# A change to a kernel

A Trainium2 kernel in Tile. Each change is traced through the code before it is run; then its result is given, and at the end why.

## The inputs

From the reference program:

~~~python
D_MODEL = 1024
BATCH = 1
SEQ = 256
DEPTH = 2
D_FF = 2816
NORM_EPS = 1e-6
NSA_HEADS = 8
NSA_KV_HEADS = 2
NSA_GROUP = NSA_HEADS // NSA_KV_HEADS
NSA_HEAD_DIM = 64
CMP_BLOCK = 32
CMP_STRIDE = 16
SEL_BLOCK = 64
SEL_TOPK = 16
WINDOW = 512
Q_BLOCK = 128
ROPE_THETA = 10000.0
FORCE_SCORE = 1e4
SSD_HEADS = 16
SSD_HEAD_DIM = 64
SSD_D_INNER = SSD_HEADS * SSD_HEAD_DIM
SSD_GROUPS = 2
SSD_STATE = 128
SSD_CONV = 4
SSD_CHUNK = 128
SSD_NORM_EPS = 1e-5
RWKV_HEAD_DIM = 64
RWKV_HEADS = D_MODEL // RWKV_HEAD_DIM
DECAY_LORA = 64
AAA_LORA = 64
GATE_LORA = 160
RWKV_GN_EPS = 64e-5
N_EVEN = (DEPTH + 1) // 2
N_ODD = DEPTH // 2
NSA_Q_W = NSA_HEADS * NSA_HEAD_DIM
NSA_KV_W = NSA_KV_HEADS * NSA_HEAD_DIM
SSD_XBC = SSD_D_INNER + 2 * SSD_GROUPS * SSD_STATE
IN_SPLITS = (NSA_Q_W, NSA_KV_W, NSA_KV_W, NSA_KV_W, NSA_KV_W, NSA_KV_W, NSA_KV_W,
             NSA_HEADS * 3, SSD_D_INNER, SSD_XBC, SSD_HEADS)
IN_WIDTH = sum(IN_SPLITS)
MIX_OUT_WIDTH = NSA_Q_W + SSD_D_INNER
~~~

The reference program's inputs, by name, type and shape:

~~~text
x: float32 [1, 256, 1024]
norm_gains: float32 [2, 6, 1024]
ffn1_w_gate: float32 [2, 1024, 2816]
ffn1_w_up: float32 [2, 1024, 2816]
ffn1_w_down: float32 [2, 2816, 1024]
ffn2_w_gate: float32 [2, 1024, 2816]
ffn2_w_up: float32 [2, 1024, 2816]
ffn2_w_down: float32 [2, 2816, 1024]
ab_w_in: float32 [1, 1024, 3880]
a_cmp_pe_k: float32 [1, 32, 64]
a_cmp_w1_k: float32 [1, 2048, 64]
a_cmp_w2_k: float32 [1, 64, 64]
a_cmp_pe_v: float32 [1, 32, 64]
a_cmp_w1_v: float32 [1, 2048, 64]
a_cmp_w2_v: float32 [1, 64, 64]
b_conv_w: float32 [1, 4, 1, 1536]
b_conv_b: float32 [1, 1536]
b_dt_bias: float32 [1, 16]
b_a_log: float32 [1, 16]
b_d_skip: float32 [1, 16]
b_norm_w: float32 [1, 1024]
ab_w_out: float32 [1, 1536, 1024]
c_mu: float32 [1, 6, 1024]
c_w_r: float32 [1, 1024, 1024]
c_w_k: float32 [1, 1024, 1024]
c_w_v: float32 [1, 1024, 1024]
c_w_o: float32 [1, 1024, 1024]
c_w0: float32 [1, 1024]
c_w1: float32 [1, 1024, 64]
c_w2: float32 [1, 64, 1024]
c_a0: float32 [1, 1024]
c_a1: float32 [1, 1024, 64]
c_a2: float32 [1, 64, 1024]
c_g1: float32 [1, 1024, 160]
c_g2: float32 [1, 160, 1024]
c_k_k: float32 [1, 1024]
c_k_a: float32 [1, 1024]
c_r_k: float32 [1, 16, 64]
c_ln_g: float32 [1, 1024]
c_ln_b: float32 [1, 1024]
~~~

## The kernel

This version passes the check below. Parts that the changes do not touch are left out, as marked.

~~~python
from contextlib import ExitStack, contextmanager
import numpy as np
import concourse.bass as bass
import concourse.tile as tile
from concourse import mybir
from concourse._compat import with_exitstack
from concourse.masks import make_identity
F32 = mybir.dt.float32
F32R = mybir.dt.float32r
I32 = mybir.dt.int32
AF = mybir.ActivationFunctionType
ALU = mybir.AluOpType
PSUM = bass.MemoryType.PSUM
P = 128
S = 256
D = 1024
FF = 2816
KD = D // P
NT = S // P
RING = 4
RINGX = 6
# ... lines 22 to 33 left out
def _mix0_units():
    w = ("ab_w_in", 0)
    qc = Q_COLS
    kc, vc, ks, vs, kw, vw, gl, z, xbc, dt = 512, 640, 768, 896, 1024, 1152, 1280, 1304, 2328, 3864
    kv = [(o, o + 128) for o in (kc, ks, kw, vc)]
    gcols = [(gl + 3 * (4 * v + g) + b, gl + 3 * (4 * v + g) + b + 1) for b in range(3) for g in range(4) for v in range(2)]
    rest = [(vs, vs + 128), (vw, vw + 128)] + gcols + [(dt, dt + 16)]
# ... lines 41 to 47 left out
def _weight_units():
    a, b, c, o = _mix0_units()
    sq = lambda n: [((n, 0), k, 1, [(0, D)]) for k in range(KD)]
# ... lines 51 to 63 left out
def _unit_array(inputs, unit):
# ... lines 65 to 67 left out
    src, k0, kt, cols = unit
# ... lines 69 to 74 left out
    return np.concatenate(parts, axis=2)
def _unit_cols(unit):
    if len(unit) == 3:
        return 1, D
    src, k0, kt, cols = unit
    n = len(src) if isinstance(src[0], tuple) else 1
    return kt, n * sum(hi - lo for lo, hi in cols)
class _Trunk:
    def __init__(self, ctx, tc, x, wst, rows, pv, tabs, cw, lw, out):
        self.tc, self.nc = tc, tc.nc
        self.x, self.wst, self.rows, self.out = x, wst, rows, out
        self.pv, self.tabs, self.cw, self.lw = pv, tabs, cw, lw
# ... lines 87 to 90 left out
        self.rings = []
        self.sm = pool("sm", 4)
        self.xp = pool("xp", 4)
        self.ringa = pool("ringa", RING)
        self.ident = self.cp.tile([P, P], F32, name="ident")
# ... lines 96 to 99 left out
    def unit(self, unit):
# ... lines 101 to 106 left out
        ring = self.rings[self.count % len(self.rings)]
# ... lines 108 to 118 left out
    def row(self, i, n=D, tag="grow", bufs=2, pool=None):
        t = (pool or self.wk).tile([P, n], F32, name="grow", tag=tag, bufs=bufs)
        self.nc.sync.dma_start(t, self.rows[i, :n].partition_broadcast(P))
        return t
    def rsqrt(self, ss, n, scale, eps):
        nc = self.nc
        h = self.sm.tile([P, n], F32, name="rs_h", tag=f"rs_h{n}")
        y = self.sm.tile([P, n], F32, name="rs_y", tag=f"rs_y{n}")
        a = self.sm.tile([P, n], F32, name="rs_a", tag=f"rs_a{n}")
        src = ss[0]
        if len(ss) == 2:
            nc.vector.tensor_add(h, ss[0], ss[1])
            src = h
        nc.vector.tensor_scalar(h, src, 0.5 * scale, 0.5 * eps, op0=ALU.mult, op1=ALU.add)
        nc.vector.tensor_scalar(y.bitcast(I32), h.bitcast(I32), -0.5, float(0x5F3759DF - 0x400000 - 0x80000000),
                                op0=ALU.mult, op1=ALU.add)
        for _ in range(3):
            if n == 1:
                nc.vector.scalar_tensor_tensor(a, y, h, y, op0=ALU.mult, op1=ALU.mult)
            else:
                nc.vector.tensor_mul(a, y, y)
# ... lines 140 to 145 stand in the diff
        for i, s in enumerate(src):
            junk = self.wk.tile([P, 512], F32, name="junk", tag="junk", bufs=1)
            nc.scalar.activation(junk, s, AF.Square, accum_out=st[:, i:i + 1])
        return [st[:, 0:1], st[:, 1:2]]
    def prenorm(self, t, grow, kind):
        nc = self.nc
        xs = self.xs[t]
        halves = [slice(512 * h, 512 * h + 512) for h in range(2)]
        stats = lambda: self.rsqrt(self.sumsq([xs[:, sl] for sl in halves]), 1, 1.0 / D, 1e-6)
        r = None if kind == "ffn" else stats()
        if t == 0 and kind == "plain":
            self.hT = self.xp.tile([P, KD, S + 1], F32, name="hT", tag="x8")
            nc.gpsimd.memset(self.hT[:, :, 0:1], 0.0)
        elif t == 0:
            self.xt = [self.xp.tile([P, KD, S], F32R, name=n, tag="x8") for n in ("xth", "xtl")]
        ts = slice(P * t, P * t + P)
        for h, sl in enumerate(halves):
            xn = self.wk.tile([P, 512], F32, name="xn", tag="w2k", bufs=3)
            if kind == "ffn":
                nc.vector.tensor_mul(xn, xs[:, sl], grow[:, sl])
            else:
                nc.vector.scalar_tensor_tensor(xn, xs[:, sl], r, grow[:, sl], op0=ALU.mult, op1=ALU.mult)
            if kind == "plain":
                tp = self.tpp.tile([P, 4, P], F32, name="tp", tag="tp")
# ... lines 170 to 180 left out
        tp = self.tpp.tile([P, 4, P], F32, name="tp", tag="tp")
# ... lines 182 to 199 left out
    def lagged(self, units, work, lag):
        pend = []
        for i, u in enumerate(units):
            w = self.unit(u)
            work(0, i, w)
            pend.append((i, w))
            if len(pend) > lag:
                work(1, *pend.pop(0))
        return lambda: [work(1, *p) for p in pend]
    def ffn(self, units, gpost, xt, last, kind=None, after=None):
        nc, tc = self.nc, self.tc
        st = {}
        hth = {}
        htl = {}
        def chunk_end(t, c, gate, up, n):
# ... lines 215 to 222 left out
            tp = self.tpp.tile([P, 4, P], F32, name="tp", tag="tp")
            for j in range(nj):
                nc.tensor.transpose(tp[:, j, :], sg[:, P * j:P * j + P], self.ident)
            ts = slice(P * t, P * t + P)
            nc.scalar.copy(hth[c][:, :nj, ts], tp[:, :nj, :])
            nc.vector.tensor_sub(htl[c][:, :nj, ts], tp[:, :nj, :], hth[c][:, :nj, ts].bitcast(F32))
        def work(t, i, w):
            wh, wl = w
            xh, xl, _ = xt[t]
            ts = slice(P * t, P * t + P)
            if i < 44:
                c, ph = (i // 8, i % 8) if i < 40 else (5, i - 40)
                m, h = ph // 4, ph % 4
                if h == 0:
                    st[t, m] = self.acc.tile([P, 512], F32, name="acc", tag="acc")
# ... lines 238 to 245 left out
            else:
                ft = i - 44
                if ft == 0:
                    for h in range(2):
                        st[t, "y", h] = self.acc.tile([P, 512], F32, name="acc", tag="acc")
# ... lines 251 to 254 left out
        with self.psum(6, 0), self.ring(RINGX), tc.tile_pool(name="hp", bufs=1, reuse_waits="tile") as hp, self.work_pool():
            if xt is None:
                g = self.row(0)
                xt = [self.prenorm(t, g, "ffn") for t in range(NT)]
            grow_post = self.row(gpost)
            rest = self.lagged(units, work, RING + RINGX - 2)
            return self.finish(lambda t: [st[t, "y", 0], st[t, "y", 1]], rest, grow_post, True, last, kind, after)
    def finish(self, y, rest, grow_post, half, last, kind=None, after=None):
        nc = self.nc
        grow = None if last is None else self.row(last)
        nxt = []
        for t in range(NT):
            if t == 1:
                rest()
            self.postnorm(t, y(t), grow_post, half)
            if last is None:
                nc.sync.dma_start(self.out[P * t:P * t + P, :], self.xs[t])
            else:
                nxt.append(self.prenorm(t, grow, kind))
                if after:
                    after(t)
        return nxt
    def work_pool(self):
        return self.set_pool("wk", self.tc.tile_pool(name="wk", bufs=2, reuse_waits="tile"))
    @contextmanager
    def set_pool(self, name, pool):
        with pool as p:
# ... lines 282 to 292 stand in the diff
    @contextmanager
    def psum(self, acc, fill):
        tc = self.tc
        with tc.tile_pool(name="acc", bufs=acc, space=PSUM, reuse_waits="tile") as self.acc, tc.tile_pool(name="tpp", bufs=2, space=PSUM, reuse_waits="tile") as self.tpp:
            if fill:
                with tc.tile_pool(name="fill", bufs=fill, space=PSUM, reuse_waits="tile") as self.fill:
                    yield
            else:
                yield
    def mix0(self, ph, gpost, xt, last):
        nc, tc = self.nc, self.tc
        f2 = lambda a: a.rearrange("p a b -> p (a b)")
# ... lines 305 to 317 stand in the diff
        tabs = mx.tile([P, 956], F32, name="tabs")
        nc.sync.dma_start(tabs, self.tabs[:, 0:956])
        pv = mx.tile([P, 108], F32, name="pv")
        nc.sync.dma_start(pv, self.pv[:, 0:108])
        small = mx.tile([P, 32], F32, name="small")
        nc.sync.dma_start(small, self.rows[12, :32].partition_broadcast(P))
        rope = lambda t, k: tabs[:, 192 * t + 96 * k:192 * t + 96 * k + 96]
# ... lines 325 to 341 stand in the diff
            v = src.rearrange("p (h c d) -> p h c d", c=2, d=32)
            cb = tb[:, None, 0:32].to_broadcast([P, 2 * n, 32])
            r = b4([64 * n], "rp")
            nc.vector.tensor_mul(dst.rearrange("p (h d) -> p h d", d=32), src.rearrange("p (h d) -> p h d", d=32), cb)
            rv = r.rearrange("p (h c d) -> p h c d", c=2, d=32)
            for c in range(2):
                nc.vector.tensor_mul(rv[:, :, c, :], v[:, :, 1 - c, :],
                                     tb[:, None, 32 + 32 * c:64 + 32 * c].to_broadcast([P, n, 32]))
            nc.vector.tensor_add(dst, dst, r)
        def qkv_end(t, c, a):
            ts = slice(P * t, P * t + P)
            if c == 0:
                q = b4([512], "q")
                do_rope(t, 0, a, 8, q)
                tp = tpt()
                for j in range(4):
                    nc.tensor.transpose(tp[:, j, :], q[:, P * j:P * j + P], self.ident)
                nc.scalar.copy(qT[:, :, ts], tp)
            elif c == 1:
                k = b4([384], "k")
                do_rope(t, 1, a[:, 0:384], 6, k)
                d = b4([4, 2, 64], "d")
# ... lines 364 to 369 left out
                for j in range(4):
                    nc.tensor.transpose(tp[:, j, :], d[:, j].rearrange("p a b -> p (a b)"), self.ident)
                nc.scalar.copy(cst[0:64, :, ts], tp[0:64])
                if t == 0:
                    nc.scalar.copy(cst[64:128, :, 0:127], tp[64:128, :, 1:128])
                else:
                    nc.scalar.copy(cst[64:128, :, 127:255], tp[64:128])
                tp = tpt()
                for j in range(2):
                    nc.tensor.transpose(tp[:, j, :], k[:, P * (j + 1):P * (j + 2)], self.ident)
                for v in range(2):
                    vs = slice(64 * v, 64 * v + 64)
                    nc.scalar.copy(kTz[vs, v, :, ts], tp[vs, 0:2, :])
            else:
                nc.scalar.copy(vtok[:, t, :], a[:, 0:256])
                nc.scalar.copy(gl[:, t, :], a[:, 256:280])
                nc.vector.tensor_add(dtr[:, t, :], a[:, 280:296], small[:, 0:16])
        def work_a(t, i, w):
            wh, wl = w
            xh, xl, _ = xt[t]
            c, h = i // 4, i % 4
            n = wh.shape[2]
            if h == 0:
                st[t] = acc()
            for k in range(2):
                kk = 2 * h + k
# ... lines 396 to 407 stand in the diff
            a = self.fill.tile([P, S], F32, name="fill", tag="fill")
# ... lines 409 to 430 stand in the diff
            nc.gpsimd.memset(kcz, 0.0)
            for s in range(2):
                hid_ps = acc()[0:64]
                w1 = cwp[:, 1024 * s:1024 * s + 1024].rearrange("p (j e) -> p j e", e=64)
                for j in range(16):
                    r = cst[:, 2 * s:2 * s + 2, 2 * j:2 * j + 225:16]
# ... lines 437 to 446 stand in the diff
                        nc.tensor.matmul(ps[64 * v:64 * v + 64, 0:15], w2[0:64], hid[0:64, v, :], start=True, stop=True)
                    else:
                        for i in range(v, 4, 2):
                            nc.tensor.matmul(ps[32 * i:32 * i + 15, 64 * v:64 * v + 64], hid[64:128, v, :], w2[64:128],
                                             start=True, stop=True)
                for v in range(2):
                    if s == 0:
                        nc.vector.tensor_copy(kcz[64 * v:64 * v + 64, v, :], ps[64 * v:64 * v + 64, 0:15])
# ... lines 455 to 490 stand in the diff
                sv = [s[:, i, :] for i in range(4)]
            else:
                sv = []
                for v in range(2):
                    s = acc((2, S))
                    nc.tensor.matmul(s, qT[:, g, ts], kTz[:, v], start=True, stop=True)
                    sv += [s[:, b, :] for b in range(2)]
            pr = b4([4, ns], "pr")
            sm = self.sm.tile([P, 4, 4], F32, name="s4", tag="s4")
            for i in range(4):
                nc.vector.tensor_tensor_reduce(pr[:, i, :], sv[i], cmask[:, 256 - ns:256], 1.0, -3e38,
                                               op0=ALU.add, op1=ALU.max, accum_out=sm[:, 0, i:i + 1])
            nc.vector.tensor_scalar(sm[:, 1, :], sm[:, 0, :], -1.0, None, op0=ALU.mult)
            for i in range(4):
                nc.scalar.activation(pr[:, i, :], pr[:, i, :], AF.Exp, bias=sm[:, 1, i:i + 1], accum_out=sm[:, 2, i:i + 1])
            nc.vector.reciprocal(sm[:, 3, :], sm[:, 2, :])
# ... lines 507 to 513 stand in the diff
                tp = tpt()
                for i in range(4):
                    nc.tensor.transpose(tp[:, i, :], prf[:, P * (4 * h + i):P * (4 * h + i) + P], self.ident)
                (nc.vector.tensor_copy if h else nc.scalar.copy)(pT[:, 4 * h:4 * h + 4, :], tp)
            op = acc()
            for v in range(2):
                vs = slice(64 * v, 64 * v + 64)
                for b in range(2):
                    for blk in range(nb):
# ... lines 523 to 593 stand in the diff
                                 dst_[:, 8 * g:8 * g + 8, None].to_broadcast([P, 8, 64]))
# ... lines 595 to 664 stand in the diff
    def mix(self, i, t, tmp):
        nc = self.nc
        X = self.xp.tile([P, 2, KD, P], F32R, name="mix", tag="x8")
        for hf in range(2):
            m = tmp([4, P], "mixt")
            for k in range(4):
                kk = 4 * hf + k
                nc.scalar.activation(m[:, k, :], self.hT[:, kk, 1 + P * t:1 + P * t + P], AF.Copy, scale=self.mu[:, 1, 8 * i + kk:8 * i + kk + 1])
            for k in range(4):
                kk = 4 * hf + k
                nc.vector.scalar_tensor_tensor(m[:, k, :], self.hT[:, kk, P * t:P * t + P], self.mu[:, 0, 8 * i + kk:8 * i + kk + 1], m[:, k, :],
                                               op0=ALU.mult, op1=ALU.add)
            ks = slice(4 * hf, 4 * hf + 4)
            nc.scalar.copy(X[:, 0, ks], m)
            nc.vector.tensor_sub(X[:, 1, ks], m, X[:, 0, ks].bitcast(F32))
        return X
    def mix1_start(self, t):
        self.mixk[t] = self.mix(2, t, lambda s, n: self.wk.tile([P] + s, F32, name=n, tag="w2k", bufs=3))
    def tscale(self, src, dst, scale):
        nc = self.nc
        for h in range(2):
            tp = self.tpp.tile([P, 4, P], F32, name="tp", tag="tp")
            for j in range(4):
                nc.tensor.transpose(tp[:, j, :], src[:, 512 * h + P * j:512 * h + P * j + P], self.ident)
            nc.vector.tensor_mul(dst[:, 4 * h:4 * h + 4, :], tp, scale[:, 4 * h:4 * h + 4, :])
    def mix1(self, ph, gpost, last):
# ... lines 691 to 695 left out
        f2 = lambda a: a.rearrange("p a b -> p (a b)")
        keep = ExitStack()
        keep.enter_context(self.psum(6, 0))
        self.rings = [self.ringa]
        kp = keep.enter_context(tc.tile_pool(name="kp", bufs=1, reuse_waits="tile"))
        slot = lambda shape, name: kp.tile([P] + shape, F32, name=name, tag="s", bufs=SLOTS)
        srow = lambda i: self.row(i, pool=kp, tag="s", bufs=SLOTS)
        acc = lambda shape=(512,): self.acc.tile([P] + list(shape), F32, name="acc", tag="acc")
# ... lines 704 to 715 left out
        mp = r1.enter_context(tc.tile_pool(name="mp", bufs=1, reuse_waits="tile"))
# ... lines 717 to 721 left out
        def proj_a(name, i, evac, first=None):
            st = {}
            X = first or {}
# ... lines 725 to 747 left out
        for j, i in enumerate((1, 4)):
            for t in range(NT):
                X = self.mix(i, t, mt)
# ... lines 751 to 759 left out
        for t in range(NT):
# ... lines 761 to 782 left out
            kk, sq = slot([D], "kk"), slot([D], "sq")
# ... lines 784 to 855 left out
        for t in range(NT):
            X = self.mix(5, t, mt)
# ... lines 858 to 863 left out
            tp = self.tpp.tile([P, 4, P], F32, name="tp", tag="tp")
# ... lines 865 to 879 left out
        cw = r2.enter_context(tc.tile_pool(name="cw", bufs=2, reuse_waits="tile"))
        big = lambda name: self.xp.tile([P, 4, 4, P], F32, name=name, tag="x8")
        oTh, oTl = [self.xp.tile([P, KD, S], F32R, name=n, tag="x8") for n in ("oTh", "oTl")]
# ... lines 883 to 911 left out
        for src, d in ((gaT[0], gtk), (beT[0], btk)):
            for h in range(2):
                tp = self.tpp.tile([P, 4, P], F32, name="tp", tag="tp")
# ... lines 915 to 917 left out
        def quarter(c, half):
# ... lines 919 to 933 left out
            xp = acc()
# ... lines 935 to 945 left out
            yp = acc()
# ... lines 947 to 952 left out
            if c == 0:
# ... lines 954 to 959 left out
                ms = slice(4 * half, 4 * half + 4)
# ... lines 961 to 965 left out
            sq = cw.tile([P, 512], F32, name="sq", tag="sq", bufs=1)
# ... lines 967 to 979 left out
        with self.psum(6, 0), self.ring(RINGX), self.work_pool():
            st = {}
            grow_post = self.row(gpost)
            def work_o(t, i, w):
# ... lines 984 to 989 left out
            rest = self.lagged(ph["m1o"], work_o, RING + RINGX - 2)
            return self.finish(lambda t: st[t], rest, grow_post, False, last, "ffn")
    def run(self):
# ... lines 993 to 1000 left out
        ph = _weight_units()
# ... lines 1002 to 1010 left out
def _arrays(inputs):
# ... lines 1012 to 1018 left out
    pv = np.concatenate([
# ... lines 1020 to 1026 left out
    ], axis=1)
# ... lines 1028 to 1035 left out
def _tables():
# ... lines 1037 to 1043 left out
        for scale in (f(0.125), f(1)):
# ... lines 1045 to 1049 left out
    smask = np.where(low.T, f(0), neg)
    triu = low.T.astype(f)
    cm = [(16 * np.arange(15)[None, :] + 31 <= (i + P * t)[:, None]) for t in range(NT)]
    cadd = [np.where(m, f(0), neg) for m in cm]
    cmul = [m.astype(f) for m in cm]
# ... lines 1055 to 1078 left out
~~~

## The check

Each version is built for the chip and then run in the instruction-level simulator with its race detector on. The run must end, and the outputs must be finite and agree with the reference within bounds. A version can fail by a data race, a semaphore race, a deadlock, NaN or inf, wrong values, a read of memory that it has not written, or a refusal by the build. The simulator fills memory that was never written with NaN and refuses most reads of bytes that still belong to an earlier tile. Tile gives a tile its slot at its first write; tiles of one tag take their slots in the order in which the code first writes them, while other ready work may be reordered; a deadlock over slots is found when the kernel is built. The race detector takes semaphore waits and drains, with what follows from them, as order. Queue order serves between TensorE's matmuls and transposes, except in the row-tile case below; on another engine it does not order a compute instruction's write after an earlier compute instruction's read, whatever the distance. It also counts as data races, when nothing orders them, two engines on one PSUM bank and 32-partition quadrant, reads included; two matmuls from different row tiles of one tiling mode into one bank and quadrant; and two Pool instructions in which different Q7 cores both read or both write the same 16 partitions, the cores being counted from each operand's start partition. A wait on an engine's compute instruction covers its earlier compute instructions. Most reads of SBUF or PSUM bytes last written under another tensor's name are refused, padding included.

## Change 1, to the kernel above

~~~diff
--- before.py
+++ after.py
@@ -140,6 +140,9 @@
                 nc.vector.tensor_mul(a, a, h)
             nc.vector.scalar_tensor_tensor(y, a, -1.5, y, op0=ALU.add, op1=ALU.mult)
         return y
+    def sigmoid(self, dst, src):
+        self.nc.scalar.activation(dst, src, AF.Tanh, scale=0.5)
+        self.nc.scalar.activation(dst, dst, AF.Copy, scale=0.5, bias=0.5)
     def sumsq(self, src):
         nc = self.nc
         st = self.sm.tile([P, 2], F32, name="st", tag="st")
@@ -282,11 +285,11 @@
             setattr(self, name, p)
             yield
     @contextmanager
-    def ring(self, extra):
+    def ring(self, extra, **kw):
         with ExitStack() as es:
             self.rings = [self.ringa]
             if extra:
-                b = es.enter_context(self.tc.tile_pool(name="ringb", bufs=extra, reuse_waits="tile"))
+                b = es.enter_context(self.tc.tile_pool(name="ringb", bufs=extra, reuse_waits="tile", **kw))
                 self.rings = [self.ringa, b] * RING + [b] * (extra - RING)
             yield
             self.rings = [self.ringa]
@@ -305,13 +308,11 @@
         f3 = lambda a: a.rearrange("p a b c -> p (a b c)")
         es = ExitStack()
         es.enter_context(self.psum(4, 2))
-        self.rings = [self.ringa]
-        mx = es.enter_context(tc.tile_pool(name="mx", bufs=1, reuse_waits="tile"))
-        tmp = ExitStack()
-        mw = tmp.enter_context(tc.tile_pool(name="mw", bufs=2, reuse_waits="tile"))
-        b4 = lambda shape, name: mw.tile([P] + shape, F32, name=name, tag="b4", bufs=5)
-        t2 = lambda shape, name: mw.tile([P] + shape, F32, name=name, tag="t2", bufs=4)
-        t1 = lambda shape, name: mw.tile([P] + shape, F32, name=name, tag="t1", bufs=4)
+        pool = lambda stack, name, **kw: stack.enter_context(tc.tile_pool(name=name, bufs=1, reuse_waits="tile", **kw))
+        mx = pool(es, "mx")
+        sa = ExitStack()
+        ma = pool(sa, "ma", side="right")
+        b4 = lambda shape, name: ma.tile([P] + shape, F32, name=name, tag="b4", bufs=6)
         acc = lambda shape=(512,): self.acc.tile([P] + list(shape), F32, name="acc", tag="acc")
         tpt = lambda: self.tpp.tile([P, 4, P], F32, name="tp", tag="tp")
         st = {}
@@ -325,17 +326,23 @@
         o = 384
         cmask, smask, triu = tabs[:, o:o + 256], tabs[:, o + 256:o + 384], tabs[:, o + 384:o + 512]
         o += 512
-        cadd = [tabs[:, o + 15 * t:o + 15 * t + 15] for t in range(NT)]
-        cmul = [tabs[:, o + 30 + 15 * t:o + 45 + 15 * t] for t in range(NT)]
-        convw = pv[:, 0:48].rearrange("p (m i) -> p m i", i=4)
-        convb, dskip, normw = pv[:, 48:60], pv[:, 60:68], pv[:, 68:76]
+        cadd = tabs[:, o:o + 30].rearrange("p (t c) -> p t c", t=NT)
+        cmul = tabs[:, o + 30:o + 60].rearrange("p (t c) -> p t c", t=NT)
+        conv = mx.tile([P, 60], F32, name="conv")
+        nc.vector.tensor_scalar(conv, pv[:, 0:60], 0.5, None, op0=ALU.mult)
+        convw, convb = conv[:, 0:48].rearrange("p (m i) -> p m i", i=4), conv[:, 48:60]
+        dskip, normw = pv[:, 60:68], pv[:, 68:76]
         pe = [pv[:, 76:92], pv[:, 92:108]]
-        qT = mx.tile([P, 4, S], F32, name="qT")
-        kTz = mx.tile([P, 2, 2, S], F32, name="kTz")
-        vtok = mx.tile([P, NT, 256], F32, name="vtok")
-        cst = mx.tile([P, 4, S], F32, name="cst")
+        identr = mx.tile([P, P], F32R, name="identr")
+        nc.vector.tensor_copy(identr, self.ident)
+        smaskr = mx.tile([P, P], F32R, name="smaskr")
+        nc.vector.tensor_copy(smaskr, smask)
         gl = mx.tile([P, NT, 24], F32, name="gl")
         dtr = mx.tile([P, NT, 16], F32, name="dtr")
+        qT = ma.tile([P, 4, S], F32, name="qT")
+        kTz = ma.tile([P, 2, 2, S], F32, name="kTz")
+        vtok = ma.tile([P, NT, 256], F32, name="vtok")
+        cst = ma.tile([P, 4, S], F32, name="cst")
         nc.gpsimd.memset(kTz, 0.0)
         def do_rope(t, k, src, n, dst):
             tb = rope(t, k)
@@ -396,12 +403,13 @@
                 self.mm3(st[t][:, :n], xh[:, kk, :], xl[:, kk, :], wh[:, k, :], wl[:, k, :], kk == 0, kk == 7)
             if h == 3:
                 qkv_end(t, c, st[t])
-        self.lagged(ph["m0a"], work_a, RING - 1)()
-        oTh = mx.tile([P, 4, S], F32R, name="oTh")
-        oTl = mx.tile([P, 4, S], F32R, name="oTl")
-        xsT = mx.tile([P, 8, S], F32, name="xsT")
-        bcT = mx.tile([P, 4, S], F32, name="bcT")
-        zsT = mx.tile([P, 8, S], F32, name="zsT")
+        with self.ring(RINGX):
+            self.lagged(ph["m0a"], work_a, RING + RINGX - 2)()
+        mb = pool(es, "mb")
+        oTh = mb.tile([P, 4, S], F32R, name="oTh")
+        oTl = mb.tile([P, 4, S], F32R, name="oTl")
+        xsT = mb.tile([P, 8, S], F32, name="xsT")
+        bcT = mb.tile([P, 4, S], F32, name="bcT")
         xh2, xl2 = self.xt
         def proj_b(unit):
             wh, wl = self.unit(unit)
@@ -409,22 +417,27 @@
             for k in range(8):
                 self.mm3(a, wh[:, k, :], wl[:, k, :], xh2[:, k, :], xl2[:, k, :], k == 0, k == 7)
             return a
-        def do_xbc(i, unit):
-            a = proj_b(unit)
+        def do_xbc(i):
+            a = proj_b(ph["m0x"][i])
             m = [8, 9, 10, 11, 0, 1, 2, 3, 4, 5, 6, 7][i]
-            xp = mw.tile([P, S + 3], F32, name="xp", tag="xpad")
-            nc.gpsimd.memset(xp[:, 0:3], 0.0)
-            nc.scalar.copy(xp[:, 3:], a)
             c = xsT[:, m, :] if m < 8 else bcT[:, m - 8, :]
-            nc.vector.tensor_scalar(c, xp[:, 0:S], convw[:, m, 0:1], convb[:, m:m + 1], op0=ALU.mult, op1=ALU.add)
-            for i in range(1, 4):
-                nc.vector.scalar_tensor_tensor(c, xp[:, i:i + S], convw[:, m, i:i + 1], c, op0=ALU.mult, op1=ALU.add)
-        cwp = mx.tile([P, 2048 + 64], F32, name="cwp", tag="xd8")
+            nc.scalar.activation(c, a, AF.Identity, scale=convw[:, m, 3:4], bias=convb[:, m:m + 1])
+            for d in range(1, 4):
+                nc.vector.scalar_tensor_tensor(c[:, d:], a[:, 0:S - d], convw[:, m, 3 - d:4 - d], c[:, d:], op0=ALU.mult, op1=ALU.add)
+            th = mx.tile([P, S], F32, name="th", tag="th", bufs=2)
+            nc.scalar.activation(th, c, AF.Tanh)
+            nc.vector.scalar_tensor_tensor(c, th, 1.0, c, op0=ALU.add, op1=ALU.mult)
+        def do_z(i):
+            a = proj_b(ph["m0z"][i])
+            th = mx.tile([P, S], F32, name="th", tag="th", bufs=2)
+            nc.scalar.activation(th, a, AF.Tanh, scale=0.5)
+            nc.vector.scalar_tensor_tensor(zsT[:, i, :], th, 1.0, a, op0=ALU.add, op1=ALU.mult)
+        cwp = ma.tile([P, 2048 + 64], F32, name="cwp")
         nc.sync.dma_start(cwp, self.cw)
-        kcz = mx.tile([P, 2, 15], F32, name="kcz")
-        vrep = mx.tile([P, 4, 64], F32, name="vrep")
-        gates = mx.tile([P, NT, 24], F32, name="gates")
-        nc.scalar.activation(gates, gl, AF.Sigmoid)
+        kcz = ma.tile([P, 2, 15], F32, name="kcz")
+        vrep = ma.tile([P, 4, 64], F32, name="vrep")
+        gates = ma.tile([P, NT, 24], F32, name="gates")
+        self.sigmoid(gates, gl)
         def compress():
             w2 = cwp[:, 2048:2112]
             nc.gpsimd.memset(vrep, 0.0)
@@ -437,10 +450,15 @@
                     nc.tensor.matmul(hid_ps[:, 0:30], w1[:, j, :], r, start=j == 0, stop=j == 15)
                 for j in range(16):
                     nc.tensor.matmul(hid_ps[:, 32:33], w1[:, j, :], pe[s][:, j:j + 1], start=j == 0, stop=j == 15)
-                bias = self.sm.tile([64, 1], F32, name="cb", tag="cb")
-                nc.vector.tensor_copy(bias, hid_ps[:, 32:33])
-                hid = t1([2, 15], "hid")
-                nc.scalar.activation(f2(hid)[64 * s:64 * s + 64], hid_ps[:, 0:30], AF.Silu, bias=bias)
+                bias = self.sm.tile([64, 2], F32, name="cb", tag="cb")
+                nc.vector.tensor_copy(bias[:, 0:1], hid_ps[:, 32:33])
+                nc.vector.tensor_scalar(bias[:, 1:2], bias[:, 0:1], 0.5, None, op0=ALU.mult)
+                hid = ma.tile([P, 2, 15], F32, name="hid", tag="hid", bufs=2)
+                hv = f2(hid)[64 * s:64 * s + 64]
+                ht = ma.tile([64, 2, 30], F32, name="ht", tag="ht", bufs=2)
+                nc.scalar.activation(ht[:, 0, :], hid_ps[:, 0:30], AF.Tanh, scale=0.5, bias=bias[:, 1:2])
+                nc.scalar.activation(ht[:, 1, :], hid_ps[:, 0:30], AF.Identity, scale=0.5, bias=bias[:, 1:2])
+                nc.vector.scalar_tensor_tensor(hv, ht[:, 0, :], 1.0, ht[:, 1, :], op0=ALU.add, op1=ALU.mult)
                 ps = acc()
                 for v in range(2):
                     if s == 0:
@@ -455,36 +473,36 @@
                     else:
                         for i in range(v, 4, 2):
                             nc.vector.tensor_copy(vrep[32 * i:32 * i + 15, i, :], ps[32 * i:32 * i + 15, 64 * v:64 * v + 64])
-        compress()
-        def attend_cmp(t):
-            ts = slice(P * t, P * t + P)
-            pc = t1([8, 32], "pc")
+        pcT = [ma.tile([P, 2, P], F32, name=f"pcT{t}") for t in range(NT)]
+        def attend_cmp():
+            pc = ma.tile([P, NT, 8, 32], F32, name="pc")
             nc.gpsimd.memset(pc, 0.0)
-            sc = acc((4, 2, 16))
-            for g in range(4):
-                nc.tensor.matmul(sc[:, g, :, 0:15], qT[:, g, ts], kcz, start=True, stop=True)
-            sb = t1([8, 15], "scb")
-            c8 = self.sm.tile([P, 4, 8], F32, name="c8", tag="c8")
-            nc.vector.tensor_add(sb, sc.rearrange("p g v c -> p (g v) c")[:, :, 0:15], cadd[t][:, None, :].to_broadcast([P, 8, 15]))
-            nc.vector.tensor_reduce(c8[:, 0, :], sb, axis=mybir.AxisListType.X, op=ALU.max)
-            nc.vector.tensor_sub(sb, sb, c8[:, 0, :, None].to_broadcast([P, 8, 15]))
+            sc = acc((NT, 8, 16))
+            for t in range(NT):
+                for g in range(4):
+                    nc.tensor.matmul(sc[:, t, 2 * g:2 * g + 2, 0:15], qT[:, g, P * t:P * t + P], kcz, start=True, stop=True)
+            sb = ma.tile([P, NT, 8, 15], F32, name="scb")
+            sh = [P, NT, 8, 15]
+            c8 = self.sm.tile([P, 4, NT, 8], F32, name="c8", tag="c8")
+            nc.vector.tensor_add(sb, sc[:, :, :, 0:15], cadd[:, :, None, :].to_broadcast(sh))
+            nc.vector.tensor_reduce(c8[:, 0], sb, axis=mybir.AxisListType.X, op=ALU.max)
+            nc.vector.tensor_sub(sb, sb, c8[:, 0, :, :, None].to_broadcast(sh))
             nc.scalar.activation(sb, sb, AF.Exp)
-            nc.vector.tensor_mul(sb, sb, cmul[t][:, None, :].to_broadcast([P, 8, 15]))
-            nc.vector.tensor_reduce(c8[:, 1, :], sb, axis=mybir.AxisListType.X, op=ALU.add)
-            nc.vector.tensor_scalar(c8[:, 1, :], c8[:, 1, :], 1e-30, None, op0=ALU.max)
-            nc.vector.reciprocal(c8[:, 2, :], c8[:, 1, :])
-            nc.vector.tensor_mul(c8[:, 3, :], c8[:, 2, :], gates[:, t, 0:8])
-            nc.vector.tensor_mul(pc[:, :, 0:15], sb, c8[:, 3, :, None].to_broadcast([P, 8, 15]))
-            pcT = mx.tile([P, 2, P], F32, name="pcT", tag="pcT", bufs=2)
+            nc.vector.tensor_mul(sb, sb, cmul[:, :, None, :].to_broadcast(sh))
+            nc.vector.tensor_reduce(c8[:, 1], sb, axis=mybir.AxisListType.X, op=ALU.add)
+            nc.vector.tensor_scalar(c8[:, 1], c8[:, 1], 1e-30, None, op0=ALU.max)
+            nc.vector.reciprocal(c8[:, 2], c8[:, 1])
+            nc.vector.tensor_mul(c8[:, 3], c8[:, 2], gates[:, :, 0:8])
+            nc.vector.tensor_mul(pc[:, :, :, 0:15], sb, c8[:, 3, :, :, None].to_broadcast(sh))
             tp = tpt()
-            for h in range(2):
-                nc.tensor.transpose(tp[:, h, :], f2(pc[:, 4 * h:4 * h + 4, :]), self.ident)
-            nc.scalar.copy(pcT, tp[:, 0:2, :])
-            return pcT
-        def attend(t, g, pcT):
+            for t in range(NT):
+                for h in range(2):
+                    nc.tensor.transpose(tp[:, 2 * t + h, :], pc[:, t, 4 * h:4 * h + 4, :].rearrange("p a b -> p (a b)"), self.ident)
+            for t in range(NT):
+                nc.scalar.copy(pcT[t], tp[:, 2 * t:2 * t + 2, :])
+        def scores(t, g):
             ts = slice(P * t, P * t + P)
             ns = P * (t + 1)
-            nb = t + 1
             if t == 0:
                 s = acc((4, P))
                 nc.tensor.matmul(s.rearrange("p (v b) n -> p v b n", v=2), qT[:, g, ts], kTz[:, :, :, 0:P], start=True, stop=True)
@@ -507,7 +525,14 @@
             gv = gates[:, t, 8:24].rearrange("p (b j) -> p j b", b=2)[:, 2 * g:2 * g + 2, :]
             nc.vector.tensor_mul(sm[:, 3, :].rearrange("p (v b) -> p v b", v=2), sm[:, 3, :].rearrange("p (v b) -> p v b", v=2), gv)
             for i in range(4):
-                nc.vector.tensor_scalar(pr[:, i, :], pr[:, i, :], sm[:, 3, i:i + 1], None, op0=ALU.mult)
+                if i % 2:
+                    nc.scalar.activation(pr[:, i, :], pr[:, i, :], AF.Copy, scale=sm[:, 3, i:i + 1])
+                else:
+                    nc.vector.tensor_scalar(pr[:, i, :], pr[:, i, :], sm[:, 3, i:i + 1], None, op0=ALU.mult)
+            return pr
+        def values(t, g, pr):
+            ts = slice(P * t, P * t + P)
+            nb = t + 1
             pT = b4([4 * nb, P], "pT")
             prf = f2(pr)
             for h in range(nb):
@@ -523,71 +548,83 @@
                         nc.tensor.matmul(op[vs, 0:P], vtok[:, blk, P * b + 64 * v:P * b + 64 * v + 64],
                                          pT[:, (2 * v + b) * nb + blk, :], start=b + blk == 0, stop=False)
                 j = 2 * g + v
-                nc.tensor.matmul(op[vs, 0:P], vrep[:, j % 4, :], pcT[:, j // 4, :], start=False, stop=True)
+                nc.tensor.matmul(op[vs, 0:P], vrep[:, j % 4, :], pcT[t][:, j // 4, :], start=False, stop=True)
             nc.scalar.copy(oTh[:, g, ts], op[:, 0:P])
             nc.vector.tensor_sub(oTl[:, g, ts], op[:, 0:P], oTh[:, g, ts].bitcast(F32))
-        pcT = [attend_cmp(t) for t in range(NT)]
-        for t in range(NT):
-            for g in range(4):
-                attend(t, g, pcT[t])
-        for i, u in enumerate(ph["m0x"]):
-            do_xbc(i, u)
-        nc.scalar.activation(bcT, bcT, AF.Silu)
-        for h in range(2):
-            nc.scalar.activation(xsT[:, 4 * h:4 * h + 4, :], xsT[:, 4 * h:4 * h + 4, :], AF.Silu)
         dt = mx.tile([P, NT, 16], F32, name="dt")
         da = mx.tile([P, NT, 16], F32, name="da")
         aexp = mx.tile([P, 16], F32, name="aexp")
         e, s1, s2, pl = [mx.tile([P, NT, 16], F32, name=f"sp{i}") for i in range(4)]
-        nc.scalar.activation(aexp, small[:, 16:32], AF.Exp)
-        nc.vector.scalar_tensor_tensor(f2(e), f2(dtr), -1.0, f2(dtr), op0=ALU.mult, op1=ALU.max)
-        nc.scalar.activation(e, e, AF.Exp, scale=-1.0)
-        nc.vector.tensor_scalar(s1, e, 2.0, None, op0=ALU.add)
-        nc.vector.reciprocal(s1, s1)
-        nc.vector.tensor_mul(s1, s1, e)
-        nc.vector.tensor_mul(s2, s1, s1)
-        nc.vector.tensor_scalar(pl, s2, 1.0 / 17, 1.0 / 15, op0=ALU.mult, op1=ALU.add)
-        for n in (13, 11, 9, 7, 5, 3, 1):
-            nc.vector.tensor_mul(pl, pl, s2)
-            nc.vector.tensor_scalar(pl, pl, 1.0 / n, None, op0=ALU.add)
-        nc.vector.scalar_tensor_tensor(f2(pl), f2(pl), 2.0, f2(s1), op0=ALU.mult, op1=ALU.mult)
-        nc.vector.scalar_tensor_tensor(f2(dt), f2(dtr), 0.0, f2(pl), op0=ALU.max, op1=ALU.add)
-        nc.vector.scalar_tensor_tensor(da, dt, -1.0, aexp[:, None, :].to_broadcast([P, NT, 16]), op0=ALU.mult, op1=ALU.mult)
         ones = mx.tile([P, P], F32, name="ones")
-        nc.gpsimd.memset(ones, 1.0)
         nacs = mx.tile([P, NT, 16], F32, name="nacs")
-        ps = acc()
-        for c in range(NT):
-            nc.tensor.matmul(ps[:, 16 * c:16 * c + 16], triu, da[:, c, :], start=True, stop=True)
-        nc.tensor.matmul(ps[:, 32:48], ones, da[:, 0, :], start=True, stop=True)
-        nc.vector.tensor_scalar(f2(nacs), ps[:, 0:32], -1.0, None, op0=ALU.mult)
         dst_ = mx.tile([P, 16], F32, name="dstate")
-        nc.vector.tensor_add(dst_, ps[:, 32:48], nacs[:, 0, :])
-        nc.scalar.activation(dst_, dst_, AF.Exp)
-        cbT = mx.tile([P, NT, 2, P], F32, name="cbT")
-        ps = acc()
-        for c in range(NT):
-            cs = slice(P * c, P * c + P)
+        def steps():
+            nc.scalar.activation(aexp, small[:, 16:32], AF.Exp)
+            nc.vector.scalar_tensor_tensor(f2(e), f2(dtr), -1.0, f2(dtr), op0=ALU.mult, op1=ALU.max)
+            nc.scalar.activation(e, e, AF.Exp, scale=-1.0)
+            nc.vector.tensor_scalar(s1, e, 2.0, None, op0=ALU.add)
+            nc.vector.reciprocal(s1, s1)
+            nc.vector.tensor_mul(s1, s1, e)
+            nc.vector.tensor_mul(s2, s1, s1)
+            nc.vector.tensor_scalar(pl, s2, 1.0 / 17, 1.0 / 15, op0=ALU.mult, op1=ALU.add)
+            for n in (13, 11, 9, 7, 5, 3, 1):
+                nc.vector.tensor_mul(pl, pl, s2)
+                nc.vector.tensor_scalar(pl, pl, 1.0 / n, None, op0=ALU.add)
+            nc.vector.scalar_tensor_tensor(f2(pl), f2(pl), 2.0, f2(s1), op0=ALU.mult, op1=ALU.mult)
+            nc.vector.scalar_tensor_tensor(f2(dt), f2(dtr), 0.0, f2(pl), op0=ALU.max, op1=ALU.add)
+            nc.vector.scalar_tensor_tensor(da, dt, -1.0, aexp[:, None, :].to_broadcast([P, NT, 16]), op0=ALU.mult, op1=ALU.mult)
+            nc.gpsimd.memset(ones, 1.0)
+            ps = acc()
+            for c in range(NT):
+                nc.tensor.matmul(ps[:, 16 * c:16 * c + 16], triu, da[:, c, :], start=True, stop=True)
+            nc.tensor.matmul(ps[:, 32:48], ones, da[:, 0, :], start=True, stop=True)
+            nc.vector.tensor_scalar(f2(nacs), ps[:, 0:32], -1.0, None, op0=ALU.mult)
+            nc.vector.tensor_add(dst_, ps[:, 32:48], nacs[:, 0, :])
+            nc.scalar.activation(dst_, dst_, AF.Exp)
+        compress()
+        attend_cmp()
+        items = [(t, g) for t in range(NT) for g in range(4)]
+        probs = {}
+        for n in range(12):
+            if n < 8:
+                probs[n] = scores(*items[n])
+            if n == 3:
+                steps()
+            if 2 <= n < 10:
+                values(*items[n - 2], probs.pop(n - 2))
+            do_xbc(n)
+        sa.close()
+        sb = ExitStack()
+        ms = pool(sb, "ms", side="right")
+        t2 = lambda shape, name: ms.tile([P] + shape, F32, name=name, tag="t2", bufs=4)
+        t3 = lambda shape, name: ms.tile([P] + shape, F32, name=name, tag="t3", bufs=4)
+        es.enter_context(self.ring(RINGX - 1))
+        zsT = ms.tile([P, 8, S], F32, name="zsT")
+        cbT = ms.tile([P, NT, 2, P], F32, name="cbT")
+        xd = ms.tile([P, NT, D], F32, name="xd")
+        stT = ms.tile([P, D], F32, name="stT")
+        btok = ms.tile([P, 2, P], F32, name="btok")
+        def states():
+            ps = acc()
+            for c in range(NT):
+                cs = slice(P * c, P * c + P)
+                for g in range(2):
+                    o = P * (2 * c + g)
+                    nc.tensor.matmul(ps[:, o:o + P], bcT[:, g, cs], bcT[:, 2 + g, cs], start=True, stop=True)
+            nc.scalar.copy(f3(cbT), ps)
+            tp = tpt()
             for g in range(2):
-                o = P * (2 * c + g)
-                nc.tensor.matmul(ps[:, o:o + P], bcT[:, g, cs], bcT[:, 2 + g, cs], start=True, stop=True)
-        nc.scalar.copy(f3(cbT), ps)
-        btok = mx.tile([P, 2, P], F32, name="btok")
-        tp = tpt()
-        for g in range(2):
-            nc.tensor.transpose(tp[:, g, :], bcT[:, g, 0:P], self.ident)
-        nc.scalar.copy(btok, tp[:, 0:2, :])
-        xd = mx.tile([P, NT, D], F32, name="xd", tag="xd8")
-        for c in range(NT):
-            for h in range(2):
-                tp = tpt()
-                for j in range(4):
-                    nc.tensor.transpose(tp[:, j, :], xsT[:, 4 * h + j, P * c:P * c + P], self.ident)
-                nc.vector.tensor_mul(xd[:, c, 512 * h:512 * h + 512].rearrange("p (a b) -> p a b", b=64),
-                                     tp.rearrange("p a (b c) -> p (a b) c", c=64),
-                                     dt[:, c, 8 * h:8 * h + 8, None].to_broadcast([P, 8, 64]))
-        stT = mx.tile([P, D], F32, name="stT")
-        for g in range(2):
+                nc.tensor.transpose(tp[:, g, :], bcT[:, g, 0:P], self.ident)
+            nc.scalar.copy(btok, tp[:, 0:2, :])
+            for c in range(NT):
+                for h in range(2):
+                    tp = tpt()
+                    for j in range(4):
+                        nc.tensor.transpose(tp[:, j, :], xsT[:, 4 * h + j, P * c:P * c + P], self.ident)
+                    nc.vector.tensor_mul(xd[:, c, 512 * h:512 * h + 512].rearrange("p (a b) -> p a b", b=64),
+                                         tp.rearrange("p a (b c) -> p (a b) c", c=64),
+                                         dt[:, c, 8 * h:8 * h + 8, None].to_broadcast([P, 8, 64]))
+        def carry(g):
             xdd = t2([512], "xdd")
             nc.vector.tensor_mul(xdd.rearrange("p (a b) -> p a b", b=64),
                                  xd[:, 0, 512 * g:512 * g + 512].rearrange("p (a b) -> p a b", b=64),
@@ -595,70 +632,95 @@
             ps = acc()
             nc.tensor.matmul(ps, btok[:, g, :], xdd, start=True, stop=True)
             nc.scalar.copy(stT[:, 512 * g:512 * g + 512], ps)
-        for i, u in enumerate(ph["m0z"]):
-            nc.scalar.copy(zsT[:, i, :], proj_b(u))
-            if i % 4 == 3:
-                nc.scalar.activation(zsT[:, i - 3:i + 1, :], zsT[:, i - 3:i + 1, :], AF.Silu)
         yth, ytl = [self.xp.tile([P, KD, S], F32R, name=n, tag="x8") for n in ("yth", "ytl")]
-        for c in range(NT):
+        def decays(c, g, hq):
             cs = slice(P * c, P * c + P)
-            for g in range(2):
-                yp = acc((4, P))
-                for hq in range(2):
-                    h0 = 8 * g + 4 * hq
-                    ab = acc((4, P))
-                    for i in range(4):
-                        h = h0 + i
-                        nc.tensor.matmul(ab[:, i, :], da[:, c, h:h + 1].to_broadcast([P, P]), triu, start=True, stop=True)
-                    seg = t2([4, P], "seg")
-                    for i in range(4):
-                        nc.vector.scalar_tensor_tensor(seg[:, i, :], ab[:, i, :], nacs[:, c, h0 + i:h0 + i + 1], smask,
-                                                       op0=ALU.add, op1=ALU.min)
-                    nc.scalar.activation(seg, seg, AF.Exp)
-                    nc.vector.tensor_mul(seg, seg, cbT[:, c, g, None, :].to_broadcast([P, 4, P]))
-                    if c == 1:
-                        ca = t2([4, P], "ca")
-                        nc.scalar.activation(ca, ab, AF.Exp)
-                        nc.vector.tensor_mul(ca, ca, bcT[:, 2 + g, None, cs].to_broadcast([P, 4, P]))
-                    for i in range(4):
-                        h = h0 + i
-                        o = yp[64 * (i % 2):64 * (i % 2) + 64, 2 * hq + i // 2, :]
-                        nc.tensor.matmul(o, xd[:, c, 64 * h:64 * h + 64], seg[:, i, :], start=True, stop=c == 0)
-                        if c == 1:
-                            nc.tensor.matmul(o, stT[:, 64 * h:64 * h + 64], ca[:, i, :], start=False, stop=True)
-                y = b4([4, P], "y")
-                for m in range(4):
-                    nc.vector.scalar_tensor_tensor(y[:, m, :], xsT[:, 4 * g + m, cs], dskip[:, 4 * g + m:4 * g + m + 1], yp[:, m, :],
-                                                   op0=ALU.mult, op1=ALU.add)
-                nc.vector.tensor_mul(y, y, zsT[:, 4 * g:4 * g + 4, cs])
-                sq = b4([4, P], "sq")
-                nc.scalar.activation(sq, y, AF.Square)
-                mp = acc()
-                for m in range(4):
-                    nc.tensor.matmul(mp[:, 0:1], sq[:, m, :], ones[:, 0:1], start=m == 0, stop=m == 3)
-                r = self.rsqrt([mp[:, 0:1]], 1, 1.0 / 512, 1e-5)
-                dg = t1([P], "dg")
-                nc.vector.tensor_scalar(dg, self.ident, r, None, op0=ALU.mult)
-                rb = acc()
-                nc.tensor.matmul(rb[:, 0:P], ones, dg, start=True, stop=True)
-                for m in range(4):
-                    nc.vector.scalar_tensor_tensor(y[:, m, :], y[:, m, :], normw[:, 4 * g + m:4 * g + m + 1], rb[:, 0:P],
-                                                   op0=ALU.mult, op1=ALU.mult)
-                nc.scalar.copy(yth[:, 4 * g:4 * g + 4, cs], y)
-                nc.vector.tensor_sub(ytl[:, 4 * g:4 * g + 4, cs], y, yth[:, 4 * g:4 * g + 4, cs].bitcast(F32))
+            h0 = 8 * g + 4 * hq
+            ab = acc((4, P))
+            da4 = [da[:, c, h:h + 1].to_broadcast([P, P]) for h in range(h0, h0 + 4)]
+            seg = t2([4, P], "seg")
+            ca = None
+            if c == 0:
+                nc.tensor.matmul(ab, identr, smaskr[:, None, :].to_broadcast([P, 4, P]), start=True, stop=False)
+                for i in range(4):
+                    nc.tensor.matmul(ab[:, i, :], da4[i], triu, start=False, stop=i == 3)
+                for i in range(4):
+                    nc.scalar.activation(seg[:, i, :], ab[:, i, :], AF.Exp, bias=nacs[:, c, h0 + i:h0 + i + 1])
+            else:
+                for i in range(4):
+                    nc.tensor.matmul(ab[:, i, :], da4[i], triu, start=True, stop=True)
+                for i in range(4):
+                    nc.vector.scalar_tensor_tensor(seg[:, i, :], ab[:, i, :], nacs[:, c, h0 + i:h0 + i + 1], smask,
+                                                   op0=ALU.add, op1=ALU.min)
+                nc.scalar.activation(seg, seg, AF.Exp)
+                ca = t2([4, P], "ca")
+                nc.scalar.activation(ca, ab, AF.Exp)
+                nc.vector.tensor_mul(ca, ca, bcT[:, 2 + g, None, cs].to_broadcast([P, 4, P]))
+            nc.vector.tensor_mul(seg, seg, cbT[:, c, g, None, :].to_broadcast([P, 4, P]))
+            return seg, ca
+        def outputs(c, g, hq, yp, seg, ca):
+            for i in range(4):
+                h = 8 * g + 4 * hq + i
+                o = yp[64 * (i % 2):64 * (i % 2) + 64, 2 * hq + i // 2, :]
+                nc.tensor.matmul(o, xd[:, c, 64 * h:64 * h + 64], seg[:, i, :], start=True, stop=c == 0)
+                if c == 1:
+                    nc.tensor.matmul(o, stT[:, 64 * h:64 * h + 64], ca[:, i, :], start=False, stop=True)
+        def gated(c, g, yp):
+            cs = slice(P * c, P * c + P)
+            y = t3([4, P], "y")
+            for m in range(4):
+                nc.vector.scalar_tensor_tensor(y[:, m, :], xsT[:, 4 * g + m, cs], dskip[:, 4 * g + m:4 * g + m + 1], yp[:, m, :],
+                                               op0=ALU.mult, op1=ALU.add)
+            nc.vector.tensor_mul(y, y, zsT[:, 4 * g:4 * g + 4, cs])
+            sq = t3([4, P], "sq")
+            nc.scalar.activation(sq, y, AF.Square)
+            mr = acc()
+            for m in range(4):
+                nc.tensor.matmul(mr[:, P:P + 1], sq[:, m, :], ones[:, 0:1], start=m == 0, stop=m == 3)
+            return y, mr
+        def normed(c, g, y, mr):
+            cs = slice(P * c, P * c + P)
+            r = self.rsqrt([mr[:, P:P + 1]], 1, 1.0 / 512, 4e-5)
+            dg = ms.tile([P, P], F32, name="dg", tag="dg", bufs=2)
+            nc.vector.tensor_scalar(dg, self.ident, r, None, op0=ALU.mult)
+            nc.tensor.matmul(mr[:, 0:P], ones, dg, start=True, stop=True)
+            for m in range(4):
+                nc.vector.scalar_tensor_tensor(y[:, m, :], y[:, m, :], normw[:, 4 * g + m:4 * g + m + 1], mr[:, 0:P],
+                                               op0=ALU.mult, op1=ALU.mult)
+            nc.scalar.copy(yth[:, 4 * g:4 * g + 4, cs], y)
+            nc.vector.tensor_sub(ytl[:, 4 * g:4 * g + 4, cs], y, yth[:, 4 * g:4 * g + 4, cs].bitcast(F32))
+        states()
+        steps8 = [(c, g, hq) for c in range(NT) for g in range(2) for hq in range(2)]
+        dec, yps, gat = {}, {}, {}
+        for n in range(12):
+            if n < 8:
+                dec[n] = decays(*steps8[n])
+                do_z(n)
+            if n in (1, 2):
+                carry(n - 1)
+            if 1 <= n < 9:
+                c, g, hq = steps8[n - 1]
+                if hq == 0:
+                    yps[c, g] = acc((4, P))
+                outputs(c, g, hq, yps[c, g], *dec.pop(n - 1))
+                if hq == 1:
+                    gat[c, g] = gated(c, g, yps[c, g])
+            if n >= 4 and n % 2 == 0 and n < 12:
+                c, g, _ = steps8[n - 4]
+                normed(c, g, *gat[c, g])
         def work_o(t, i, w):
             wh, wl = w
             ts = slice(P * t, P * t + P)
             if i == 0:
-                st[t] = [acc() for h in range(2)]
+                st[t] = [acc() if t else self.fill.tile([P, 512], F32, name="fill", tag="fill") for h in range(2)]
             xh, xl = (oTh[:, i, ts], oTl[:, i, ts]) if i < 4 else (yth[:, i - 4, ts], ytl[:, i - 4, ts])
             for h in range(2):
                 hs = slice(512 * h, 512 * h + 512)
                 self.mm3(st[t][h], xh, xl, wh[:, 0, hs], wl[:, 0, hs], i == 0, i == 11)
-        tmp.close()
+        sb.close()
         with self.work_pool():
             grow_post = self.row(gpost)
-            rest = self.lagged(ph["m0o"], work_o, RING - 1)
+            rest = self.lagged(ph["m0o"], work_o, RING + RINGX - 3)
             r = self.finish(lambda t: st[t], rest, grow_post, False, last, "ffn")
         es.close()
         return r
~~~

### Trace

1. The hunks, in order.
 - `sigmoid` is new. `ring` takes keywords.
 - Pool layout: `mx` and `mb` sit on the left, `ma` then `ms` on the right. `b4` gets 6 buffers.
 - `conv`, `identr` and `smaskr` are new. `cadd` and `cmul` become `[P, NT, 15]` views.
 - m0a runs under `ring(RINGX)` with lag 8.
 - `do_xbc` works straight from PSUM. `do_z`, `th` and the Tanh form in `compress` are new. `attend_cmp` handles both t.
 - `attend` is split into `scores` and `values`. `steps` and `states` become functions.
 - A pipelined tail holds `decays`, `outputs`, `gated` and `normed`. `mr` merges two PSUM tiles. `work_o` uses `fill` for t=0, with lag 7.

2. Does the algebra hold? `conv` halves weights and bias, so c = x/2 and `(th + 1) * c` = x/2·(1+tanh(x/2)) = silu(x). Taps: the first activation uses `convw[:, m, 3:4]` at shift 0, then d=1..3 use `3-d` on `a[:, 0:S-d]` into `c[:, d:]`. The old padded form gave w[i]·x[t+i-3], which is the same. In `do_z` the result is 2·silu, so y doubles, its mean square is four times as large, and eps `4e-5` is 4·1e-5. The normed value is unchanged. The gate is 0.5·tanh(x/2)+0.5. In `compress`, `ht` holds tanh and the identity of 0.5·x+0.5·b, and the product is silu again.

3. Are the operands legal? `scalar_tensor_tensor(c[:, d:], a[:, 0:S - d], ..., c[:, d:])` has one PSUM input, and so does `do_z`. The Trainium skill's PSUM page limits VectorE to one PSUM tensor input, which holds. `hv` at s=1 starts at partition 64 while both `ht` inputs start at partition 0, so the inputs share a quadrant. `attend_cmp` has free dims 2, 8, 15, which is three. `AF.Copy` with an AP scale already occurs in `mix`.

4. Order inside `attend_cmp`. `sc` is 2·8·16 = 256 columns, one bank. Each matmul starts and stops its own columns, and column 15 is neither written nor read. Transposes land at `2*t+h` = 0..3, and the copies take `2*t:2*t+2`. `gates[:, :, 0:8]` is in g,v order, and `values` picks j=2g+v with `j // 4` and `j % 4`. `pc` is memset over all 32 columns first. Each `pcT{t}` has its own name, as the `sp{i}` tiles do.

5. First loop, slots of `b4` (6). n=0: pr0. n=1: pr1. n=2: pr2, pT0, then pr0 and pT0 end. n=3: pr3, pT1. In the middle, n=6: pr4, pr5, pr6, pT4, four live. n=8, 9 run only `values`. Nothing waits on a later release. `acc`: `scores` at t=1 takes two, `op` one, `steps` one; each is consumed before the next stage. `do_xbc(n)` covers 0..11, so the weight order m0x then m0z is kept.

6. Who writes `ones`, `da`, `dt` and `nacs`? `steps()` runs at n=3, before `states` and `decays`. `dtr` is written in `qkv_end` and lies in `mx`, which stays open. All `ma` tiles have their last use by n=9, before `sa.close()`.

7. `decays` with c=0. `matmul(ab, identr, smaskr..., start=True, stop=False)` covers all 512 columns and sets their bits; the four `da4` matmuls with `start=False` add. Could another start clear the bits in between? The four follow directly into the same tile, and a bank belongs to one tile, so no. The result is mask + acs, and Exp with bias `nacs` gives the old segment. Unmasked differences are at most 0, so the dropped `min` changes nothing there; masked ones rest on the size of `neg`, whose definition is left out. Identity times mask is exact apart from F32R rounding of 0 or `neg`. Only slice 3 carries stop, and the skill says `last_mm` has no observable effect on hardware. For c=1, `ab` is read raw for `ca`, and that branch keeps the old form.

8. Second loop, `acc` with 4 slots.
 - n=1: ab1, the carry tile, yp00.
 - n=2: ab2, the carry tile, then mr00, and yp00 ends in `gated`.
 - n=3: ab3, yp01, with mr00 kept.
 - n=4: ab4, yp01, mr00, mr01: at most four, and ab4 and yp01 end on work already issued. Then `normed` ends mr00.
 - n=6 repeats this with yp10, mr01 and mr10. n=8 gates (1,1) and norms (1,0). n=10 norms (1,1).
 No cycle arises.

9. `t2` with 4 slots: n=1 has seg0, seg1, xdd. n=5 has seg4, ca4, seg5, ca5, exactly four, then `outputs` frees two. n=7 is the same. `carry` runs only at n=1, 2, before any `ca`. `t3`: y00, sq00, y01, sq01 at n=4; `sq` ends with the mean matmuls. At n=6, y01, y10 and sq10 fit. `stT` half g is written at n=1 and n=2, and first read at n=5.

10. Does `mr` lose its column? The mean goes to column P, `rsqrt` reads it, `dg` depends on `r`, and only then does `matmul(mr[:, 0:P], ones, dg, start=True)` clear bits, not data. Column P is not read again. The read and the write are ordered through `dg`, so there is no bank race.

11. `z` is now produced inside the loop. `gated(0,0)` at n=2 reads `zsT` 0..3, but `do_z` has run only for 0, 1 and 2 if index equals n. Counting again: `steps8[1]` = (0,0,1) is handled at n=2, and that branch calls `gated`. `do_z(n)` runs before it in the same trip, so units 0..2 are written and `zsT[:, 3, :]` is not. The read is `nc.vector.tensor_mul(y, y, zsT[:, 4 * g:4 * g + 4, cs])` with g=0, that is rows 0..3. Row 3 is first written by `do_z(3)` at n=3, later in program order. Tile derives dependencies from written order, so this read takes no wait on that write; the write waits for the read instead.

12. Does another line fill row 3 earlier? `zsT = ms.tile([P, 8, S], ...)` has no memset, and `ms` lies on the right over bytes that `ma` held. For g=1, `gated(0,1)` at n=4 reads rows 4..7 with only 0..4 written: three more rows are missing. For c=1 at n=6, rows 0..3 are complete, and at n=8 all are.

13. The remaining places. Rings: lag 8 holds 9 units of 10 slots; lag 7 holds 8 of 9. `xp` holds the two `xt` halves plus `yth` and `ytl`, four slots. `work_o` takes two `fill` banks after the last `do_z`. The left pools close in reverse order: ring, `mb`, `mx`. The full space sum cannot be formed, since the base pools are left out.

14. Weighing: the algebra, slots and banks close. The read of `zsT[:, 3, :]` at n=2 does not, on any schedule, because the write is recorded after it. Those bytes are either never written or still belong to a closed `ma` tile, and the simulator refuses the read. The refusal comes before any output is compared. The forecast is a read of unwritten or foreign memory.

Verdict before the run: it reads memory that it has not written, or goes out of bounds (chance of passing: 4 in 100).

### Result

The version read memory that it had not written, or went out of bounds.

~~~text
RuntimeError: Attempt to read data for sbuf tensor zsT_2954 (id: 446) accessed memory that's potentially conflicting with
  - pT_2679 (line 315, id: 423)
~~~

## Trying a fix

Steps 11 and 12 found it: `zsT_2954` is read at n=2 with row 3 unwritten, over closed `ma` bytes of `pT_2679` (line 315, the `b4` lambda). A repair must finish rows 0..3 by n=2 and 4..7 by n=4, so `do_z` needs two units per trip.

~~~diff
--- before.py
+++ after.py
@@ -696,5 +696,7 @@
             if n < 8:
                 dec[n] = decays(*steps8[n])
-                do_z(n)
+                if n < 4:
+                    do_z(2 * n)
+                    do_z(2 * n + 1)
             if n in (1, 2):
                 carry(n - 1)
~~~

Rows 0..5 are written before `gated(0,0)` at n=2 and all eight before `gated(0,1)` at n=4, so each read follows its writes. The unit order stays 0..7, and no tile is added. Two projections in a row fit the two `fill` and two `th` buffers, each freed by ScalarE and VectorE work already issued. The remaining risk is a wrong value or race in the tail that the refusal hid, chiefly the F32R mask seed, whose `neg` is not printed. Chance of passing: 85 in 100.

The patched version passed the check.

The pass confirms that the pacing cures the fault; no chip ran it. It gives up the spread of z projections over n=4..7, and mends the n=4 read too. Two claims are too strong: "`do_z` needs two units per trip" (eight rows by n=4 need doubles in only three of five trips), and "must finish rows 0..3 by n=2" (delaying `gated` would also serve).

## Why change 1 failed

A read is ordered only behind writes that the code records before it; the checker refuses most reads of bytes last written under another name. That the refused row is row 3 at n=2 is likely, since the message gives no row.

Before the change, the loop over `ph["m0z"]` filled `zsT` before any gating. A chip would be harmed too (not run): leftover bytes for row 3 and rows 5..7 at c=0 would give wrong `y`.

The trace in hindsight. The forecast was right, and by the real cause. Step 11 decided it, by counting the `zsT` rows that exist when `gated` first runs; step 12 found the second short read and the leftover bytes. Step 7 left the size of `neg` open, and step 13 the space sum, both on left-out lines. The patched version passed and touches neither, so the check accepts both there. The message settles step 14's either-or: the bytes still belonged to an earlier tile.

To carry over. When a producer loop is merged into a software-pipelined loop, list for each consumer trip every row that its slice reads, and compare it with the rows written by that trip in code order. A producer index equal to the trip number is too slow for a consumer that already reads rows 0..3 at n=2.
